# A change to a kernel

A Trainium2 kernel in raw Bass. Each change is traced through the code before it is run; then its result is given, and at the end why.

## The inputs

From the reference program:

~~~python
D_MODEL = 2048
BATCH = 1
SEQ = 256
DEPTH = 1
HEAD_DIM = 128
A_Q_HEADS = 8
A_KV_HEADS = 2
A_WINDOW = 128
A_BLOCK = 128
B_HEADS = 8
GRID_W = 64
B_WIN_R = 8
B_WIN_C = 16
B_QBLK_R = 8
B_QBLK_C = 16
D_FF = 5632
MACARON_W = 0.5
RMS_EPS = 1e-6
NEG_INF = -1e30
A_Q_W = A_Q_HEADS * HEAD_DIM
A_KV_W = A_KV_HEADS * HEAD_DIM
B_W = B_HEADS * HEAD_DIM
IN_PROJ_W = A_Q_W + 2 * A_KV_W + 3 * B_W + 2 * D_MODEL
kernel_name = "hybrid_window_gqa_natten2d_macaron"
_drawn_inputs = setup_inputs
def setup_inputs(seed: int = 0) -> dict:
    key = jax.random.key(seed)
    ks = jax.random.split(key, 20)
    f32 = jnp.float32
    def w(k, shape, fan_in):
        return jax.random.normal(k, shape, f32) * (fan_in ** -0.5)
    def gain(k):
        return 1.0 + 0.05 * jax.random.normal(k, (DEPTH, D_MODEL), f32)
    return {
        "x": jax.random.normal(ks[0], (BATCH, SEQ, D_MODEL), f32),
        "ffn1_pre_g": gain(ks[1]),
        "ffn1_w_in": w(ks[2], (DEPTH, D_MODEL, 2 * D_FF), D_MODEL),
        "ffn1_w_out": w(ks[3], (DEPTH, D_FF, D_MODEL), D_FF),
        "ffn1_post_g": gain(ks[4]),
        "mix_pre_g": gain(ks[5]),
        "w_in": w(ks[6], (DEPTH, D_MODEL, IN_PROJ_W), D_MODEL),
        "b_gate": 0.01 * jax.random.normal(ks[7], (DEPTH, 2 * D_MODEL), f32),
        "sink_a": jax.random.normal(ks[8], (DEPTH, A_Q_HEADS), f32),
        "rpb_b": 0.02 * jax.random.normal(ks[9], (DEPTH, B_HEADS, 2 * B_WIN_R - 1, 2 * B_WIN_C - 1), f32),
        "w_up_a": w(ks[10], (DEPTH, A_Q_W, D_MODEL), A_Q_W),
        "w_up_b": w(ks[11], (DEPTH, B_W, D_MODEL), B_W),
        "w_out": w(ks[12], (DEPTH, D_MODEL, D_MODEL), D_MODEL),
        "mix_post_g": gain(ks[13]),
        "ffn2_pre_g": gain(ks[14]),
        "ffn2_w_in": w(ks[15], (DEPTH, D_MODEL, 2 * D_FF), D_MODEL),
        "ffn2_w_out": w(ks[16], (DEPTH, D_FF, D_MODEL), D_FF),
        "ffn2_post_g": gain(ks[17]),
    }
def setup_inputs(seed=0):
    import zlib
    import numpy as np
    out = dict(_drawn_inputs(seed))
    spreads = {}
    factors = {'b_gate': 8.0, 'rpb_b': 6.602, 'ffn2_post_g': 3.582}
    for name, (base, spread) in spreads.items():
        noise = np.random.default_rng([zlib.crc32(name.encode()), seed]).standard_normal(out[name].shape)
        drawn = base * np.exp(spread * noise) if base else spread * noise
        out[name] = __import__('jax').numpy.asarray(drawn.astype(out[name].dtype))
    for name, factor in factors.items():
        out[name] = (out[name] * factor).astype(out[name].dtype)
    return out
~~~

## The kernel

This version passes the check below. Parts that the changes do not touch are left out, as marked.

~~~python
import concourse.bass as bass
from concourse import mybir
import numpy as np
F32 = mybir.dt.float32
F32R = mybir.dt.float32r
ALU = mybir.AluOpType
ACT = mybir.ActivationFunctionType
AX = mybir.AxisListType
P = 128
SEQ = 256
TT = SEQ // P
D = 2048
DC = D // P
DFF = 5632
FC = DFF // P
NB = 512
QK_BLOCKS = 9
GATE_BLOCKS = 2 * D // NB
A_Q, A_KV, B_H = 8, 2, 8
HD = 128
SCALE = HD ** -0.5
GRID_W, ROWS = 64, SEQ // 64
RPB_C = 31
RPB_USED = 2 * ROWS - 1
PADW = 2 * GRID_W - 1
EPS = 1e-6
RAW = 4
WS = 8
SKEW = 8
UNITS = 24
RPB_FIRST = 32
RPB_EVERY = 36
WARM = 16
FFN_IN_BLOCKS = 2 * DFF // NB
OUT_BLOCKS = D // NB
C_F1IN = 0
C_F1OUT = C_F1IN + FFN_IN_BLOCKS * DC
C_QKV = C_F1OUT + OUT_BLOCKS * FC
C_GATE = C_QKV + QK_BLOCKS * DC
C_UP = C_GATE + GATE_BLOCKS * DC
C_WOUT = C_UP + OUT_BLOCKS * 2 * A_Q
C_F2IN = C_WOUT + OUT_BLOCKS * DC
C_F2OUT = C_F2IN + FFN_IN_BLOCKS * DC
C_END = C_F2OUT + OUT_BLOCKS * FC
B_F1IN = 0
B_F1OUT = B_F1IN + FFN_IN_BLOCKS
B_QKV = B_F1OUT + OUT_BLOCKS
B_GATE = B_QKV + QK_BLOCKS
B_UP = B_GATE + GATE_BLOCKS
B_WOUT = B_UP + 2 * OUT_BLOCKS
B_F2IN = B_WOUT + OUT_BLOCKS
B_F2OUT = B_F2IN + FFN_IN_BLOCKS
B_END = B_F2OUT + OUT_BLOCKS
M_F1 = 0
M_MIX = FFN_IN_BLOCKS // 2
M_F2 = M_MIX + OUT_BLOCKS
Z_F1 = 0
Z_QK = FFN_IN_BLOCKS // 2
Z_MIX = Z_QK + 7
Z_F2 = Z_MIX + OUT_BLOCKS - 1
QK_HEADS = [(0, 4), (4, 4), (8, 2), (10, 4), (14, 4), (18, 4), (22, 4)]
SLOPES = [2.0 ** (-8.0 * (i + 1) / A_Q) for i in range(A_Q)]
def freed_before(b):
    return b // 2 * TT
def chunks_through(b):
    for first_b, first_c, chunks in ((B_F2OUT, C_F2OUT, FC), (B_F2IN, C_F2IN, DC), (B_WOUT, C_WOUT, DC), (B_UP, C_UP, 8),
                                     (B_QKV, C_QKV, DC), (B_F1OUT, C_F1OUT, FC), (B_F1IN, C_F1IN, DC)):
        if b >= first_b:
            return first_c + (b - first_b + 1) * chunks
def in_second_ring(c):
    return any(n - WS <= c < n or n + WS <= c < n + 2 * WS for n in (C_QKV, C_F2IN))
def slots_of(c):
    return 2 * WS if any(n - WS <= c < n + 2 * WS for n in (C_QKV, C_F2IN)) else WS
def roots_through(norm, t=0):
    return norm + norm // 2 + 1 + (t if norm % 2 else 0)
def unit_tile(u):
    if u < 2 * SKEW:
        return u % SKEW, range(u // SKEW, u // SKEW + 1)
    return u - SKEW, range(TT)
def layer_kernel(nc, x, ffn1_pre_g, ffn1_w_in, ffn1_w_out, ffn1_post_g, mix_pre_g, w_in, b_gate,
# ... lines 81 to 84 left out
    with ctx:
        at = [((nc.sbuf_base + 31) // 32) * 32]
        def place(name, shape, dt, offset=None):
            size = int(np.prod(shape[1:])) * 4
            if offset is None:
                size = -(-size // 32) * 32
                offset = at[0]
                at[0] += size
            return nc.alloc_sbuf_tensor_at(name, shape, dt, offset=offset), offset
        h, _ = place("h", [P, TT, D], F32)
        XH, _ = place("XH", [P, DC, SEQ], F32R)
        XL, o_xl = place("XL", [P, DC, SEQ], F32R)
        MH, o_m = place("MH", [P, FC, SEQ], F32R)
        ML, _ = place("ML", [P, FC, SEQ], F32R)
        raw, _ = place("raw", [P, RAW, 2, NB], F32)
        WH, _ = place("WH", [P, WS, NB], F32R)
        WL, _ = place("WL", [P, WS, NB], F32R)
# ... lines 102 to 104 left out
        gainT, _ = place("gainT", [P, 3 * DC], F32)
# ... lines 106 to 118 left out
        QT, _ = place("QT", [P, 26, SEQ], F32, o); o += 26 * SEQ * 4
        V, _ = place("V", [P, TT, 10 * HD], F32, o); o += TT * 10 * HD * 4
# ... lines 121 to 123 left out
        YH, _ = place("YH", [P, 8, 2, SEQ], F32R, o); o += 8 * 2 * SEQ * 4
# ... lines 125 to 129 left out
        EH, _ = place("EH", [P, WS, NB], F32R, o_m)
        EL, _ = place("EL", [P, WS, NB], F32R, o_m + FC * SEQ * 4)
# ... lines 132 to 137 left out
        Z, _ = place("Z", [P, TT, NB], F32, o_yl + 4096)
        Y, _ = place("Y", [P, TT, NB], F32, o_yl + 8192)
        Zmix, _ = place("Zmix", [P, TT, NB], F32, o_m)
        Ymix, _ = place("Ymix", [P, TT, NB], F32, o_m + 4096)
        zscr = nc.dram_tensor("turned_blocks", [TT * P * NB], F32)
        rscr = nc.dram_tensor("rpb_padded", [B_H * RPB_USED * GRID_W * PADW], F32)
        acc = ctx.enter_context(nc.psum_tensor("acc", [P, 4, NB], F32))
        tp = ctx.enter_context(nc.psum_tensor("tp", [P, 4, NB], F32))
        def weight_hi(c):
            return (EH if in_second_ring(c) else WH)[:, c % WS, :]
        def weight_lo(c):
            return (EL if in_second_ring(c) else WL)[:, c % WS, :]
        def turned(u):
            return tp[:, u % 4, 0:len(unit_tile(u)[1]) * P]
        def unit_of(x, u):
            c, tiles = unit_tile(u)
            return x[:, c, tiles[0] * P:(tiles[-1] + 1) * P]
        def sem(name):
            return ctx.enter_context(nc.semaphore(name))
        xT_landed = [sem(f"xT_landed{i}") for i in range(OUT_BLOCKS)]
        x_landed = [sem(f"x_landed{i}") for i in range(OUT_BLOCKS)]
        raw_landed = [sem(f"raw_landed{i}") for i in range(RAW)]
        gain_landed, sink_landed, post_gain_landed, gate_bias_landed, masks_landed = map(
            sem, ["gain_landed", "sink_landed", "post_gain_landed", "gate_bias_landed", "masks_landed"])
        rpb_landed = [sem(f"rpb_landed{i}") for i in range(B_H)]
        ident_ready, consts_ready, gain_ready, bias_ready = map(
            sem, ["ident_ready", "consts_ready", "gain_ready", "bias_ready"])
        pad_zeroed, pad_landed, pad_stored = map(sem, ["pad_zeroed", "pad_landed", "pad_stored"])
        hi_ready, lo_ready, chunk_done = sem("hi_ready"), sem("lo_ready"), sem("chunk_done")
        half_done = sem("half_done")
        acc_freed = [sem("acc_freed0"), sem("acc_freed1")]
        h_ready, xt_turned, xt_hi, xt_lo = map(sem, ["h_ready", "xt_turned", "xt_hi", "xt_lo"])
        squares_ready, ms_ready, rstd_ready = map(sem, ["squares_ready", "ms_ready", "rstd_ready"])
        m_ready, mt_turned, mt_hi, mt_lo = map(sem, ["m_ready", "mt_turned", "mt_hi", "mt_lo"])
        blocks_turned, blocks_stored, blocks_landed = map(sem, ["blocks_turned", "blocks_stored", "blocks_landed"])
        qt_act, qt_dve = map(sem, ["qt_act", "qt_dve"])
        scores_done, logits_ready, nmax_ready, exp_ready, prob_ready = map(
# ... lines 175 to 180 left out
        W1I, W1O, WIN, WOUT = ffn1_w_in[0], ffn1_w_out[0], w_in[0], w_out[0]
# ... lines 182 to 186 left out
        def _(sp):
            def store_blocks(z, units, di):
                sp.wait_ge(blocks_turned, TT * units + TT * di)
                sp.dma_start(zscr[:].rearrange("(t p f) -> p t f", t=TT, p=P), z[:, :, :]).then_inc(blocks_stored, 16)
            def fetch_blocks(y, units, di):
                sp.wait_ge(blocks_stored, 16 * units + 16 * di)
                for j in range(4):
                    src = bass.AP(zscr, j * P, [[NB, 32], [32 * NB, TT * 4], [1, P]])
                    sp.dma_start(y[32 * j:32 * j + 32, :, :].rearrange("p t (i f) -> p (t i) f", i=4), src).then_inc(blocks_landed, 16)
            def load(chunk, weights, chunks, col, more=0, units=None, di=0, at=0, z=Z, y=Y):
                for k in range(0, chunks, 2):
                    if units is not None and k == at:
                        store_blocks(z, units, di)
                    if units is not None and k == at + 4:
                        fetch_blocks(y, units, di)
                    piece = (chunk + k) // 2
                    if piece >= RAW:
                        sp.wait_ge(lo_ready, 2 * (piece - RAW) + 2 + more)
                    src = weights[k * P:(k + 2) * P, bass.ds(col, NB)].rearrange("(c p) n -> p c n", p=P)
                    sp.dma_start(raw[:, piece % RAW, :, :], src).then_inc(raw_landed[piece % RAW], 16)
            def ffn(c_in, c_out, wi, wo, z0, begun=0):
                if not begun:
                    load(c_in, wi, DC, 0)
                    begun = DC
                last = DFF // NB - 1
                load(c_in + begun, wi[(begun - DC) * P:, :], 2 * DC - begun, DFF)
                load(c_in + 2 * DC, wi, DC, NB)
                with sp.Fori(1, last) as i:
                    load(c_in + DC, wi, DC, i * NB + DFF, i * (2 * DC), z0, i)
                    load(c_in + 2 * DC, wi, DC, i * NB + NB, i * (2 * DC))
                load(c_out - DC, wi, DC, 2 * DFF - NB, 0, z0 + last)
                for b in range(OUT_BLOCKS):
                    if b == 0:
                        load(c_out, wo, FC, 0, 0, z0 + last + 1, 0, 16)
                    else:
                        load(c_out + b * FC, wo, FC, b * NB)
            sp.dma_start(gainsT[:, :], pre_gains).then_inc(gain_landed, 16)
            for j in range(OUT_BLOCKS):
                sp.dma_start(xT[:, 4 * j:4 * j + 4, :], x_turned[:, 4 * j:4 * j + 4, :]).then_inc(xT_landed[j], 16)
                load(C_F1IN + 2 * j, W1I[2 * j * P:, :], 2, 0)
            load(C_F1IN + 8, W1I[8 * P:, :], 4, 0)
            for j in range(2):
                sp.dma_start(h[:, :, j * NB:(j + 1) * NB], x_tiles[:, :, j * NB:(j + 1) * NB]).then_inc(x_landed[j], 16)
                load(C_F1IN + 12 + 2 * j, W1I[(12 + 2 * j) * P:, :], 2, 0)
            for j in range(2, 4):
                sp.dma_start(h[:, :, j * NB:(j + 1) * NB], x_tiles[:, :, j * NB:(j + 1) * NB]).then_inc(x_landed[j], 16)
                load(C_F1IN + DC + 2 * j - 4, W1I[(2 * j - 4) * P:, :], 2, DFF)
            ffn(C_F1IN, C_F1OUT, W1I, W1O, Z_F1, DC + 4)
            for b in range(QK_BLOCKS + GATE_BLOCKS):
                if 2 <= b < 2 + len(QK_HEADS):
                    load(C_QKV + b * DC, WIN, DC, b * NB, 0, Z_QK + b - 1)
                else:
                    load(C_QKV + b * DC, WIN, DC, b * NB)
            for u in range(OUT_BLOCKS):
                if u < 2:
                    load(C_UP + u * 16, UPA, 8, u * NB)
                else:
                    load(C_UP + u * 16, UPA, 8, u * NB, 0, Z_MIX + u - 1, 0, 0, Zmix, Ymix)
                load(C_UP + u * 16 + 8, UPB, 8, u * NB)
            load(C_WOUT, WOUT, DC, 0, 0, Z_F2, 0, 0, Zmix, Ymix)
            for b in range(1, OUT_BLOCKS):
                load(C_WOUT + b * DC, WOUT, DC, b * NB)
            ffn(C_F2IN, C_F2OUT, W2I, W2O, Z_F2)
            for t in range(TT):
                for j in range(OUT_BLOCKS):
                    sp.wait_ge(h_ready, (2 * TT + t) * OUT_BLOCKS + j + 1)
                    sp.dma_start(out_tiles[:, t, j * NB:(j + 1) * NB], h[:, t, j * NB:(j + 1) * NB]).then_inc(stored, 16)
            sp.wait_ge(stored, 16 * TT * OUT_BLOCKS)
        @block.gpsimd
        def _(pool):
            pool.memset(ident[:, :], 0.0).then_inc(ident_ready, 1)
            pool.wait_ge(ident_ready, 1)
            pool.affine_select(out=ident[:, :], in_=ident[:, :], compare_op=ALU.not_equal, fill=1.0, base=0,
                               pattern=[[-1, P]], channel_multiplier=1).then_inc(ident_ready, 1)
            pool.dma_start(sink[:, :], sink_a.broadcast_to([P, A_Q])).then_inc(sink_landed, 16)
            def inverse_root(n):
                pool.wait_ge(consts_ready, 1)
                pool.wait_ge(ms_ready, roots_through(n))
                pool.tensor_tensor(rstd[:, n, :], ms[:, n, :], neghalf[:, :], ALU.pow).then_inc(rstd_ready, 1)
            def inverse_root_of(n, t):
                pool.wait_ge(ms_ready, roots_through(n, t))
                pool.tensor_tensor(rstd[:, n, t:t + 1], ms[:, n, t:t + 1], neghalf[:, t:t + 1], ALU.pow).then_inc(rstd_ready, 1)
            inverse_root(0)
            pool.wait_ge(xt_lo, DC)
            pool.memset(rpad[:, :], 0.0).then_inc(pad_zeroed, 1)
            pool.wait_ge(pad_zeroed, 1)
# ... lines 273 to 284 left out
            for t in range(TT):
                inverse_root_of(1, t)
            pool.wait_ge(chunk_done, C_QKV)
            pool.dma_start(distA[:, :, :], alibi_dist.rearrange("(t p) k -> p t k", p=P)).then_inc(masks_landed, 16)
            pool.dma_start(maskB[:, :, :], natten_mask.rearrange("(t p) k -> p t k", p=P)).then_inc(masks_landed, 16)
            inverse_root(2)
            for hd in range(B_H):
                for r in range(ROWS):
                    pool.wait_ge(chunk_done, C_QKV + hd * DC + 12 + 4 * r)
                    half = slice((r % 2) * GRID_W, (r % 2 + 1) * GRID_W)
                    first = (hd * RPB_USED + ROWS - 1 - r) * GRID_W * PADW + GRID_W - 1
# ... lines 296 to 312 left out
            for t in range(TT):
                inverse_root_of(5, t)
        @block.scalar
        def _(act):
            def split_hi(c, more=0):
                if c % 2 == 0:
                    act.wait_ge(raw_landed[c // 2 % RAW], 16 * (c // 2 // RAW + 1) + more * (16 // (2 * RAW)))
                if c >= WS:
                    act.wait_ge(chunk_done, c - slots_of(c) + 1 + more)
                act.activation(weight_hi(c), raw[:, c // 2 % RAW, c % 2, :], ACT.Copy).then_inc(hi_ready, 1)
            def first_hi(c):
                act.wait_ge(xT_landed[c // 4], 16)
                act.activation(XH[:, c, :], xT[:, c, :], ACT.Copy, scale=gainT[:, c:c + 1]).then_inc(xt_hi, 1)
            def normed_hi(n, u):
                c = unit_tile(u)[0]
                act.wait_ge(xt_turned, UNITS * (n - 1) + u + 1)
                act.activation(unit_of(XH, u), turned(u), ACT.Copy,
                               scale=gainT[:, n * DC + c:n * DC + c + 1]).then_inc(xt_hi, 1)
            def squares_before(norm, j, t):
                count = TT * OUT_BLOCKS * norm + TT * j + t
                if count >= TT:
                    act.wait_ge(squares_ready, count - TT + 1)
            def h_square(n, j, t):
                if n:
                    act.wait_ge(h_ready, OUT_BLOCKS * (TT * (n - 1) + t) + j + 1)
                else:
                    act.wait_ge(x_landed[j], 16)
                squares_before(2 * n, j, t)
                act.activation(tmp[:, t, :], h[:, t, j * NB:(j + 1) * NB], ACT.Square,
                               accum_out=ssq[:, 2 * n, t, j:j + 1]).then_inc(squares_ready, 1)
            def silu_gate(b, norm, z_before=None, di=0):
                act.wait_ge(chunk_done, chunks_through(b) + 2 * DC * di)
                act.wait_ge(rstd_ready, roots_through(norm))
                if z_before is not None:
                    act.wait_ge(blocks_turned, TT * z_before + TT * di)
                for t in range(TT):
                    act.activation(tmp[:, t, :], acc[:, 2 * (b % 2) + t, :], ACT.Silu,
                                   scale=rstd[:, norm, t:t + 1]).then_inc(acc_freed[b % 2], 1)
            def turned_hi(dst, first):
                act.wait_ge(mt_turned, 2)
                for t in range(TT):
                    act.activation(dst[:, first:first + 4, t * P:(t + 1) * P],
                                   tp[:, t, :].rearrange("p (a b) -> p a b", a=4), ACT.Copy).then_inc(mt_hi, 1)
            def fetched_hi(y, z, dst, first, di=0):
                act.wait_ge(blocks_landed, 64 * (z + 1) + 64 * di)
                for t in range(TT):
                    act.activation(dst[:, bass.ds(first, 4), t * P:(t + 1) * P].rearrange("p a (i s) -> p a i s", i=4),
                                   y[:, t, :].rearrange("p (i a s) -> p a i s", i=4, a=4), ACT.Copy).then_inc(mt_hi, 1)
            def out_squares(b, norm, j):
                act.wait_ge(chunk_done, chunks_through(b))
                for t in range(TT):
                    squares_before(norm, j, t)
                    act.activation(tmp[:, t, :], acc[:, 2 * (b % 2) + t, :], ACT.Square,
                                   accum_out=ssq[:, norm, t, j:j + 1]).then_inc(squares_ready, 1)
            def half_squares(b, norm, t):
                if t == 0:
                    act.wait_ge(half_done, norm // 2 + 1)
                else:
                    act.wait_ge(chunk_done, chunks_through(b))
                squares_before(norm, OUT_BLOCKS - 1, t)
                act.activation(tmp[:, t, :], acc[:, 2 * (b % 2) + t, :], ACT.Square,
                               accum_out=ssq[:, norm, t, OUT_BLOCKS - 1:OUT_BLOCKS]).then_inc(squares_ready, 1)
            def enter(n, chunk, b_last):
                for c in range(WS):
                    split_hi(chunk + c)
                half_squares(b_last, 2 * n - 1, 0)
                for c in range(8, 11):
                    split_hi(chunk + c)
                for u in range(4):
                    normed_hi(n, u)
                half_squares(b_last, 2 * n - 1, 1)
                for u in range(4, 8):
                    normed_hi(n, u)
                split_hi(chunk + 11)
                for u in range(8, 12):
                    normed_hi(n, u)
                split_hi(chunk + 12)
                for u in range(12, 16):
                    normed_hi(n, u)
                for c in range(13, 15):
                    split_hi(chunk + c)
                for u in range(16, 20):
                    normed_hi(n, u)
                split_hi(chunk + 15)
                for j in range(OUT_BLOCKS):
                    for t in range(TT):
                        h_square(n, j, t)
                    normed_hi(n, 20 + j)
            def ffn(c_in, c_out, b_in, b_out, z0, norm, n):
                if n == 0:
                    for c in range(DC):
                        first_hi(c)
                        split_hi(c_in + c)
                        if c >= 14:
                            h_square(0, 0, c - 14)
                for c in range(DC):
                    split_hi(c_in + DC + c)
                    if n == 0 and c < 6:
                        h_square(0, c // TT + 1, c % TT)
                    if c == (14 if n == 0 else 8):
                        silu_gate(b_in, norm)
                for c in range(DC):
                    split_hi(c_in + 2 * DC + c)
                last = DFF // NB - 1
                with act.Fori(1, last) as i:
                    for c in range(DC):
                        split_hi(c_in + DC + c, i * (2 * DC))
                        if c == 5:
                            fetched_hi(Y, z0 - 1, MH, i * 4 - 4, i)
                        if c == 8:
                            silu_gate(b_in, norm, z0, i)
                    for c in range(DC):
                        split_hi(c_in + 2 * DC + c, i * (2 * DC))
                for c in range(DC):
                    split_hi(c_out - DC + c)
                    if c == 5:
                        fetched_hi(Y, z0 + last - 1, MH, 4 * last - 4)
                    if c == 8:
                        silu_gate(b_out - 2, norm, z0 + last)
                for b in range(OUT_BLOCKS):
                    for c in range(FC):
                        split_hi(c_out + b * FC + c)
                        if b == 0 and c == 22:
                            fetched_hi(Y, z0 + last, MH, 4 * last)
                        if b and c == 8:
                            out_squares(b_out + b - 1, norm + 1, b - 1)
            def copy_qt(q, first, k):
                act.wait_ge(blocks_landed, 64 * (Z_QK + q + 1))
                act.activation(QT[:, first:first + k, 0:P].rearrange("p a (i s) -> p a i s", i=4),
                               Y[:, 0, :].rearrange("p (i a s) -> p a i s", i=4, a=4)[:, 0:k, :, :], ACT.Copy).then_inc(qt_act, 1)
            def exps(n, hd, a_head):
                act.wait_ge(nmax_ready, n + 1)
                if a_head:
                    act.activation(esink[:, n, :], nmax[:, n, :], ACT.Exp, bias=sink[:, hd:hd + 1]).then_inc(exp_ready, 1)
                for t in range(TT):
                    act.activation(prob[n % 2][:, t, :], prob[n % 2][:, t, :], ACT.Exp, bias=nmax[:, n, t:t + 1],
                                   accum_out=psum_[:, n, t:t + 1]).then_inc(exp_ready, 1)
            def copy_probT(n):
                act.wait_ge(prob_turned, n + 1)
                if n:
                    act.wait_ge(y_done, n)
                act.activation(probT[:, :, :], tp[:, 1, :].rearrange("p (a b) -> p a b", a=TT),
                               ACT.Copy).then_inc(probT_ready, 1)
            def split_y_hi(n, hd, a):
                act.wait_ge(y_done, n + 1)
                act.activation(YH[:, hd, a, :], tp[:, 2, 0:SEQ], ACT.Copy).then_inc(y_hi, 1)
            def finish_heads(c, g):
                if c == 2:
                    split_y_hi(2 * g, g, 1)
                    copy_probT(2 * g + 1)
                if c == 5:
                    split_y_hi(2 * g + 1, g, 0)
            def sigmoids(u):
                for side in range(2):
                    b = B_GATE + side * OUT_BLOCKS + u
                    act.wait_ge(acc_freed[b % 2], freed_before(b) + TT)
                    for t in range(TT):
                        g = gates[:, t, side * D + u * NB:side * D + (u + 1) * NB]
                        act.activation(g, g, ACT.Sigmoid).then_inc(sig_ready, 1)
            act.wait_ge(ident_ready, 2)
            act.activation(neghalf[:, :], ident[:, 0:TT], ACT.Copy, scale=0.0, bias=-0.5).then_inc(consts_ready, 1)
            act.wait_ge(mt_lo, 1)
            ffn(C_F1IN, C_F1OUT, B_F1IN, B_F1OUT, Z_F1, 0, 0)
# ... lines 476 to 493 left out
            for u in range(OUT_BLOCKS):
                for c in range(16):
                    split_hi(C_UP + u * 16 + c)
                    if u == 0:
                        finish_heads(c, A_Q - 1)
                    if c == 10:
                        sigmoids(u)
                    if u >= 2 and c == 5:
                        fetched_hi(Ymix, Z_MIX + u - 2, XH, 4 * (u - 2))
            for b in range(OUT_BLOCKS):
                for c in range(DC):
                    split_hi(C_WOUT + b * DC + c)
                    if b and c == 8:
                        out_squares(B_WOUT + b - 1, 3, b - 1)
                    if b == 0 and c == 5:
                        fetched_hi(Ymix, Z_F2 - 1, XH, 8)
                    if b == 0 and c == 14:
                        turned_hi(XH, 12)
            enter(2, C_F2IN, B_F2IN - 1)
            ffn(C_F2IN, C_F2OUT, B_F2IN, B_F2OUT, Z_F2, 4, 2)
            for t in range(TT):
                half_squares(B_END - 1, 5, t)
        @block.vector
        def _(dve):
            steps = [0]
            def done(ins):
                steps[0] += 1
                ins.then_inc(dve_step, 1)
                dve.wait_ge(dve_step, steps[0])
            def split_lo(c, more=0):
                dve.wait_ge(hi_ready, c + 1 + more)
                dve.tensor_tensor(weight_lo(c), raw[:, c // 2 % RAW, c % 2, :],
                                  weight_hi(c).bitcast(F32), ALU.subtract).then_inc(lo_ready, 1)
            def first_lo(c):
                dve.wait_ge(xt_hi, c + 1)
                dve.scalar_tensor_tensor(out=XL[:, c, :], in0=xT[:, c, :], scalar=gainT[:, c:c + 1],
                                         in1=XH[:, c, :].bitcast(F32), op0=ALU.mult, op1=ALU.subtract).then_inc(xt_lo, 1)
            def normed_lo(n, u):
                c = unit_tile(u)[0]
                dve.wait_ge(xt_hi, DC + UNITS * (n - 1) + u + 1)
                dve.scalar_tensor_tensor(out=unit_of(XL, u), in0=turned(u),
                                         scalar=gainT[:, n * DC + c:n * DC + c + 1], in1=unit_of(XH, u).bitcast(F32),
                                         op0=ALU.mult, op1=ALU.subtract).then_inc(xt_lo, 1)
            def mean_square(norm):
                done(dve.reduce_sum(ms[:, norm, :], ssq[:, norm, :, :], AX.X))
                dve.tensor_scalar(ms[:, norm, :], ms[:, norm, :], 1.0 / D, EPS, ALU.mult, ALU.add).then_inc(ms_ready, 1)
            def mean_square_of(norm, t):
                dve.wait_ge(squares_ready, TT * OUT_BLOCKS * norm + TT * (OUT_BLOCKS - 1) + t + 1)
                done(dve.reduce_sum(ms[:, norm, t:t + 1], ssq[:, norm, t, :], AX.X))
                dve.tensor_scalar(ms[:, norm, t:t + 1], ms[:, norm, t:t + 1], 1.0 / D, EPS, ALU.mult, ALU.add).then_inc(ms_ready, 1)
            def gate_times_up(b, norm, di=0):
                dve.wait_ge(chunk_done, chunks_through(b) + 2 * DC * di)
                dve.wait_ge(acc_freed[(b - 1) % 2], freed_before(b - 1) + TT + 2 * di)
                dve.wait_ge(rstd_ready, roots_through(norm))
                for t in range(TT):
                    dve.scalar_tensor_tensor(out=tmp[:, t, :], in0=acc[:, 2 * (b % 2) + t, :],
                                             scalar=rstd[:, norm, t:t + 1], in1=tmp[:, t, :],
                                             op0=ALU.mult, op1=ALU.mult).then_inc(acc_freed[b % 2], 1)
                dve.wait_ge(acc_freed[b % 2], freed_before(b) + TT + 2 * di)
                turn_blocks(Z)
            def turn_blocks(z):
                for t in range(TT):
                    dve.transpose(z[:, t, :].rearrange("p (j a s) -> p a j s", j=4, a=4),
                                  tmp[:, t, :].rearrange("p (a j s) -> p a j s", a=4, j=4)).then_inc(blocks_turned, 1)
            def fetched_lo(y, j, hi, lo, first, di=0):
                for t in range(TT):
                    dve.wait_ge(mt_hi, TT * j + t + 1 + TT * di)
                    dve.tensor_tensor(lo[:, bass.ds(first, 4), t * P:(t + 1) * P].rearrange("p a (i s) -> p a i s", i=4),
                                      y[:, t, :].rearrange("p (i a s) -> p a i s", i=4, a=4),
                                      hi[:, bass.ds(first, 4), t * P:(t + 1) * P].bitcast(F32).rearrange("p a (i s) -> p a i s", i=4),
                                      ALU.subtract).then_inc(mt_lo, 1)
            def turned_lo(j, hi, lo, first):
                for t in range(TT):
                    dve.wait_ge(mt_hi, TT * j + t + 1)
                    dve.tensor_tensor(lo[:, first:first + 4, t * P:(t + 1) * P],
                                      tp[:, t, :].rearrange("p (a b) -> p a b", a=4),
                                      hi[:, first:first + 4, t * P:(t + 1) * P].bitcast(F32),
                                      ALU.subtract).then_inc(mt_lo, 1)
            def times_post_gain(b, n, j, gp, weight, t):
                dve.wait_ge(post_gain_landed, 16 * (n + 1))
                dve.wait_ge(squares_ready, TT * OUT_BLOCKS * (2 * n + 1) + TT * j + t + 1)
                dve.scalar_tensor_tensor(out=fg[:, t, j * NB:(j + 1) * NB], in0=acc[:, 2 * (b % 2) + t, :],
                                         scalar=weight, in1=gp[:, j * NB:(j + 1) * NB],
                                         op0=ALU.mult, op1=ALU.mult).then_inc(acc_freed[b % 2], 1)
            def block_times_post_gain(b, n, j, gp, weight):
                dve.wait_ge(chunk_done, chunks_through(b))
                for t in range(TT):
                    times_post_gain(b, n, j, gp, weight, t)
            def half_times_post_gain(b, n, gp, weight, t):
                if t == 0:
                    dve.wait_ge(half_done, n + 1)
                else:
                    dve.wait_ge(chunk_done, chunks_through(b))
                times_post_gain(b, n, OUT_BLOCKS - 1, gp, weight, t)
            def scaled(b_last, n, t):
                dve.wait_ge(acc_freed[(b_last - 1) % 2], freed_before(b_last - 1) + TT)
                dve.wait_ge(acc_freed[b_last % 2], freed_before(b_last) + t + 1)
                dve.wait_ge(rstd_ready, roots_through(2 * n + 1, t))
            def update_h(n, t, j):
                cols = slice(j * NB, (j + 1) * NB)
                dve.scalar_tensor_tensor(out=h[:, t, cols], in0=fg[:, t, cols],
                                         scalar=rstd[:, 2 * n + 1, t:t + 1], in1=h[:, t, cols],
                                         op0=ALU.mult, op1=ALU.add).then_inc(h_ready, 1)
            def enter(n, chunk, b_last, gp, weight):
                for c in range(WS):
                    split_lo(chunk + c)
                mean_square_of(2 * n - 1, 0)
                half_times_post_gain(b_last, n - 1, gp, weight, 0)
                split_lo(chunk + 8)
                scaled(b_last, n - 1, 0)
                for j in range(OUT_BLOCKS):
                    update_h(n - 1, 0, j)
                for u in range(4):
                    normed_lo(n, u)
                mean_square_of(2 * n - 1, 1)
                half_times_post_gain(b_last, n - 1, gp, weight, 1)
                for u in range(4, 6):
                    normed_lo(n, u)
                scaled(b_last, n - 1, 1)
                for j in range(OUT_BLOCKS):
                    update_h(n - 1, 1, j)
                    for u in range(2 * j + 6, 2 * j + 8):
                        if j < 3:
                            normed_lo(n, u)
                split_lo(chunk + 9)
                for u in range(12, 14):
                    normed_lo(n, u)
                split_lo(chunk + 10)
                for u in range(14, 16):
                    normed_lo(n, u)
                for c in range(11, 14):
                    split_lo(chunk + c)
                for u in range(16, 20):
                    normed_lo(n, u)
                for c in range(14, DC):
                    split_lo(chunk + c)
                for u in range(20, UNITS):
                    normed_lo(n, u)
                dve.wait_ge(squares_ready, TT * OUT_BLOCKS * (2 * n + 1))
                mean_square(2 * n)
            def ffn(c_in, c_out, b_in, b_out, m0, norm, n):
                if n == 0:
                    for c in range(DC):
                        first_lo(c)
                        split_lo(c_in + c)
                    for c in range(DC):
                        split_lo(c_in + DC + c)
                        if c == 8:
                            dve.wait_ge(squares_ready, TT * OUT_BLOCKS)
                            mean_square(0)
                else:
                    for c in range(DC):
                        split_lo(c_in + DC + c)
                for c in range(DC):
                    split_lo(c_in + 2 * DC + c)
                    if c == 8:
                        gate_times_up(b_in + 1, norm)
                last = DFF // NB - 1
                with dve.Fori(1, last) as i:
                    for c in range(DC):
                        split_lo(c_in + DC + c, i * (2 * DC))
                        if c == 5:
                            fetched_lo(Y, m0 - 1, MH, ML, i * 4 - 4, i)
                    for c in range(DC):
                        split_lo(c_in + 2 * DC + c, i * (2 * DC))
                        if c == 8:
                            gate_times_up(b_in + 1, norm, i)
                for c in range(DC):
                    split_lo(c_out - DC + c)
                    if c == 5:
                        fetched_lo(Y, m0 + last - 1, MH, ML, 4 * last - 4)
                for b in range(OUT_BLOCKS):
                    for c in range(FC):
                        split_lo(c_out + b * FC + c)
                        if b == 0 and c == 8:
                            gate_times_up(b_out - 1, norm)
                        if b == 0 and c == 22:
                            fetched_lo(Y, m0 + last, MH, ML, 4 * last)
                        if b and c == 8:
                            block_times_post_gain(b_out + b - 1, n, b - 1, gp_ffn, 0.5)
            def read_qkv(q):
# ... lines 675 to 678 left out
                for t in range(TT):
                    a, r = acc[:, 2 * (b % 2) + t, :], rstd[:, 2, t:t + 1]
                    if q in (0, 1, 3, 4):
                        dve.tensor_scalar(tmp[:, t, :], a, r, SCALE, ALU.mult, ALU.mult).then_inc(acc_freed[b % 2], 1)
                    elif q in (5, 6):
                        dve.tensor_scalar(tmp[:, t, :], a, r, None, ALU.mult).then_inc(acc_freed[b % 2], 1)
                    elif q == 2:
                        half = A_KV * HD
                        dve.tensor_scalar(tmp[:, t, 0:half], a[:, 0:half], r, None, ALU.mult)
                        dve.tensor_scalar(V[:, t, 0:half], a[:, half:2 * half], r, None, ALU.mult).then_inc(acc_freed[b % 2], 1)
                    else:
                        v0 = A_KV * HD + (q - 7) * NB
                        dve.tensor_scalar(V[:, t, v0:v0 + NB], a, r, None, ALU.mult).then_inc(acc_freed[b % 2], 1)
                if q < len(QK_HEADS):
                    dve.wait_ge(acc_freed[b % 2], freed_before(b) + TT)
                    turn_blocks(Z)
            def mask_bias(hd):
                dve.wait_ge(masks_landed, 32)
                dve.wait_ge(rpb_landed[hd], 16 * ROWS)
                dve.tensor_tensor(biasB[:, hd, :, :], biasB[:, hd, :, :], maskB[:, :, :], ALU.add).then_inc(bias_ready, 1)
            def copy_qt(q, first, k):
                dve.wait_ge(blocks_landed, 64 * (Z_QK + q + 1))
                dve.tensor_copy(QT[:, first:first + k, P:2 * P].rearrange("p a (i s) -> p a i s", i=4),
                                Y[:, 1, :].rearrange("p (i a s) -> p a i s", i=4, a=4)[:, 0:k, :, :]).then_inc(qt_dve, 1)
            def read_gate(g):
                b = B_GATE + g
                dve.wait_ge(chunk_done, chunks_through(b))
                dve.wait_ge(gate_bias_landed, 16 * TT * (g + 1))
                for t in range(TT):
                    o = gates[:, t, g * NB:(g + 1) * NB]
                    dve.scalar_tensor_tensor(out=o, in0=acc[:, 2 * (b % 2) + t, :], scalar=rstd[:, 2, t:t + 1], in1=o,
                                             op0=ALU.mult, op1=ALU.add).then_inc(acc_freed[b % 2], 1)
            def logits(n, hd, a_head):
                dve.wait_ge(scores_done, n + 1)
# ... lines 713 to 717 left out
                if a_head:
                    dve.scalar_tensor_tensor(out=prob[n % 2][:, :, :], in0=distA[:, :, :], scalar=-SLOPES[hd], in1=s,
                                             op0=ALU.mult, op1=ALU.add).then_inc(logits_ready, 1)
                else:
                    dve.tensor_tensor(prob[n % 2][:, :, :], s, biasB[:, hd, :, :], ALU.add).then_inc(logits_ready, 1)
                dve.wait_ge(logits_ready, n + 1)
                done(dve.reduce_max(smax[:, n, :], prob[n % 2][:, :, :], AX.X))
                if a_head:
                    dve.tensor_scalar(nmax[:, n, :], smax[:, n, :], sink[:, hd:hd + 1], -1.0, ALU.max, ALU.mult).then_inc(nmax_ready, 1)
                else:
                    dve.tensor_scalar(nmax[:, n, :], smax[:, n, :], -1.0, None, ALU.mult).then_inc(nmax_ready, 1)
            def probabilities(n, hd, a_head):
                dve.wait_ge(exp_ready, 5 * hd + (5 if a_head else 2))
                if a_head:
                    done(dve.tensor_tensor(psum_[:, n, :], psum_[:, n, :], esink[:, n, :], ALU.add))
                done(dve.reciprocal(rinv[:, n, :], psum_[:, n, :]))
                for t in range(TT):
                    dve.tensor_scalar(prob[n % 2][:, t, :], prob[n % 2][:, t, :], rinv[:, n, t:t + 1], None, ALU.mult).then_inc(prob_ready, 1)
            def split_y_lo(n, hd, a):
                dve.wait_ge(y_hi, n + 1)
                dve.tensor_tensor(YL[:, hd, a, :], tp[:, 2, 0:SEQ], YH[:, hd, a, :].bitcast(F32),
                                  ALU.subtract).then_inc(y_lo, 1)
            def mix_a(u):
                b = B_UP + 2 * u
                dve.wait_ge(chunk_done, chunks_through(b))
                dve.wait_ge(sig_ready, 2 * TT * (u + 1))
                for t in range(TT):
                    dve.tensor_tensor(tmp[:, t, :], acc[:, 2 * (b % 2) + t, :], gates[:, t, u * NB:(u + 1) * NB],
                                      ALU.mult).then_inc(acc_freed[b % 2], 1)
            def mix_b(u):
                b = B_UP + 2 * u + 1
                dve.wait_ge(chunk_done, chunks_through(b))
                for t in range(TT):
                    g = gates[:, t, D + u * NB:D + (u + 1) * NB]
                    dve.tensor_tensor(g, acc[:, 2 * (b % 2) + t, :], g, ALU.mult).then_inc(acc_freed[b % 2], 1)
                for x in (b - 1, b):
                    dve.wait_ge(acc_freed[x % 2], freed_before(x) + TT)
# ... lines 755 to 760 left out
            dve.wait_ge(gain_landed, 16)
            dve.tensor_copy(gainT[:, :], gainsT[:, :]).then_inc(mt_lo, 1)
            dve.wait_ge(mt_lo, 1)
            ffn(C_F1IN, C_F1OUT, B_F1IN, B_F1OUT, M_F1, 0, 0)
# ... lines 765 to 834 left out
        def _(pe):
            def half(c, b, t, hi, lo, first, last):
                a, tok = acc[:, 2 * (b % 2) + t, :], slice(t * P, (t + 1) * P)
                pe.matmul(a, hi[:, tok], weight_hi(c), start=first, stop=False)
                pe.matmul(a, hi[:, tok], weight_lo(c), start=False, stop=False)
                return pe.matmul(a, lo[:, tok], weight_hi(c), start=False, stop=last)
            def chunk(c, b, hi, lo, first, last, more=0):
                pe.wait_ge(lo_ready, c + 1 + more)
                for t in range(TT):
                    mm = half(c, b, t, hi, lo, first, last)
                mm.then_inc(chunk_done, 1)
# ... lines 846 to 858 left out
            def acc_free(b, di=0):
                if freed_before(b):
                    pe.wait_ge(acc_freed[b % 2], freed_before(b) + 2 * di)
            def turn_h(n, u):
                c, tiles = unit_tile(u)
                pe.wait_ge(h_ready, OUT_BLOCKS * (TT * (n - 1) + tiles[-1]) + c // 4 + 1)
                if u >= 4:
                    pe.wait_ge(xt_lo, DC + UNITS * (n - 1) + u - 3)
                for k, t in enumerate(tiles):
                    tr = pe.transpose(tp[:, u % 4, k * P:(k + 1) * P], h[:, t, c * P:(c + 1) * P], ident[:, :])
                tr.then_inc(xt_turned, 1)
            def first_block(c0, b):
                acc_free(b)
                for c in range(DC):
                    pe.wait_ge(xt_lo, c + 1)
                    chunk(c0 + c, b, XH[:, c, :], XL[:, c, :], c == 0, c == DC - 1)
            def enter(n, c0, b):
                units = DC + UNITS * (n - 1)
                acc_free(b)
                for c in range(SKEW):
                    pe.wait_ge(xt_lo, units + c + 1)
                    pe.wait_ge(lo_ready, c0 + c + 1)
                    half(c0 + c, b, 0, XH[:, c, :], XL[:, c, :], c == 0, False)
                    if c % 2:
                        turn_h(n, c + 3)
                        turn_h(n, c + 4)
                for c in range(SKEW):
                    pe.wait_ge(xt_lo, units + SKEW + c + 1)
                    half(c0 + c, b, 1, XH[:, c, :], XL[:, c, :], c == 0, False).then_inc(chunk_done, 1)
                    if c % 2:
                        turn_h(n, SKEW + c + 3)
                        turn_h(n, SKEW + c + 4)
                for c in range(SKEW, DC):
                    pe.wait_ge(xt_lo, units + SKEW + c + 1)
                    chunk(c0 + c, b, XH[:, c, :], XL[:, c, :], False, c == DC - 1)
                    if c % 2 and SKEW + c + 4 < UNITS:
                        turn_h(n, SKEW + c + 3)
                        turn_h(n, SKEW + c + 4)
            def turn_m():
                for t in range(TT):
                    for a in range(4):
                        tr = pe.transpose(tp[:, t, a * P:(a + 1) * P], tmp[:, t, a * P:(a + 1) * P], ident[:, :])
                tr.then_inc(mt_turned, 1)
            def ffn(c_in, c_out, b_in, b_out, m0, n):
                acc_free(b_in + 1)
                with pe.Fori(0, DFF // NB - 1) as i:
                    b = b_in + 1
                    for c in range(DC):
                        chunk(c_in + DC + c, b, XH[:, c, :], XL[:, c, :], c == 0, c == DC - 1, i * (2 * DC))
                    b = b_in + 2
                    acc_free(b, i)
                    for c in range(DC):
                        chunk(c_in + 2 * DC + c, b, XH[:, c, :], XL[:, c, :], c == 0, c == DC - 1, i * (2 * DC))
                last = DFF // NB - 1
                b = b_out - 1
                acc_free(b)
                for c in range(DC):
                    chunk(c_out - DC + c, b, XH[:, c, :], XL[:, c, :], c == 0, c == DC - 1)
                for j in range(OUT_BLOCKS - 1):
                    b = b_out + j
                    acc_free(b)
                    for c in range(FC):
                        if j == 0 and c == 0:
                            pe.wait_ge(mt_lo, 1 + TT * (m0 + last))
                        if j == 0 and c == 4 * last:
                            pe.wait_ge(mt_lo, 1 + TT * (m0 + last + 1))
                        chunk(c_out + j * FC + c, b, MH[:, c, :], ML[:, c, :], c == 0, c == FC - 1)
                skewed_block(c_out + (OUT_BLOCKS - 1) * FC, b_out + OUT_BLOCKS - 1, FC, MH, ML, n)
            def scores(n, qi, ki, bank):
                if n == 0:
                    pe.wait_ge(qt_act, len(QK_HEADS))
                    pe.wait_ge(qt_dve, len(QK_HEADS))
                if n >= 2:
                    pe.wait_ge(logits_ready, n - 1)
                for t in range(TT):
                    mm = pe.matmul(tp[:, bank, t * SEQ:(t + 1) * SEQ], QT[:, qi, t * P:(t + 1) * P], QT[:, ki, :],
                                   start=True, stop=True)
                mm.then_inc(scores_done, 1)
            def turn_prob(n):
                pe.wait_ge(prob_ready, TT * (n + 1))
                if n:
                    pe.wait_ge(probT_ready, n)
                for kt in range(TT):
                    for t in range(TT):
                        o = kt * SEQ + t * P
                        tr = pe.transpose(tp[:, 1, o:o + P], prob[n % 2][:, t, kt * P:(kt + 1) * P], ident[:, :])
                tr.then_inc(prob_turned, 1)
# ... lines 946 to 1008 left out
INPUTS = ["x", "ffn1_pre_g", "ffn1_w_in", "ffn1_w_out", "ffn1_post_g", "mix_pre_g", "w_in", "b_gate", "sink_a",
          "rpb_b", "w_up_a", "w_up_b", "w_out", "mix_post_g", "ffn2_pre_g", "ffn2_w_in", "ffn2_w_out", "ffn2_post_g"]
def window_constants():
    t = np.arange(SEQ)
    dist = np.abs(t[:, None] - t[None, :]).astype(np.float32)
    dist[dist > 128] = 1e33
    col = t % GRID_W
    start = np.clip(col - 8, 0, GRID_W - 16)
    inside = (col[None, :] >= start[:, None]) & (col[None, :] < start[:, None] + 16)
    return dist, np.where(inside, 0.0, -1e30).astype(np.float32)
def kernel(**inputs):
# ... lines 1020 to 1029 left out
    args = [nc.dram_tensor(n, a.shape, mybir.dt.from_np(a.dtype), kind="ExternalInput").ap() for n, a in arrays.items()]
    out = nc.dram_tensor("out_h", (1, SEQ, D), F32, kind="ExternalOutput").ap()
# ... lines 1032 to 1035 left out
~~~

## The check

Each version is built for the chip and then run in the instruction-level simulator with its race detector on. The run must end, and the outputs must be finite and agree with the reference within bounds. A version can fail by a data race, a semaphore race, a deadlock, NaN or inf, wrong values, a read of memory that it has not written, or a refusal by the build. The simulator fills memory that was never written with NaN and refuses most reads of bytes that still belong to an earlier tile.

## Change 1, to the kernel above

~~~diff
--- before.py
+++ after.py
@@ -28,6 +28,7 @@
 WS = 8
 SKEW = 8
 UNITS = 24
+LATE = 4
 RPB_FIRST = 32
 RPB_EVERY = 36
 WARM = 16
@@ -55,9 +56,11 @@
 M_MIX = FFN_IN_BLOCKS // 2
 M_F2 = M_MIX + OUT_BLOCKS
 Z_F1 = 0
-Z_QK = FFN_IN_BLOCKS // 2
+Z_N1 = FFN_IN_BLOCKS // 2
+Z_QK = Z_N1 + 1
 Z_MIX = Z_QK + 7
-Z_F2 = Z_MIX + OUT_BLOCKS - 1
+Z_N2 = Z_MIX + OUT_BLOCKS - 1
+Z_F2 = Z_N2 + 1
 QK_HEADS = [(0, 4), (4, 4), (8, 2), (10, 4), (14, 4), (18, 4), (22, 4)]
 SLOPES = [2.0 ** (-8.0 * (i + 1) / A_Q) for i in range(A_Q)]
 def freed_before(b):
@@ -152,6 +155,10 @@
         def unit_of(x, u):
             c, tiles = unit_tile(u)
             return x[:, c, tiles[0] * P:(tiles[-1] + 1) * P]
+        def by_tile(x):
+            return x.rearrange("p (t i s) -> p t i s", t=TT, i=4)
+        def late_turned(a):
+            return Y[:, :, :].rearrange("p t (i a s) -> p a t i s", i=4, a=4)[:, a, :, :, :]
         def sem(name):
             return ctx.enter_context(nc.semaphore(name))
         xT_landed = [sem(f"xT_landed{i}") for i in range(OUT_BLOCKS)]
@@ -209,7 +216,7 @@
                     load(c_in, wi, DC, 0)
                     begun = DC
                 last = DFF // NB - 1
-                load(c_in + begun, wi[(begun - DC) * P:, :], 2 * DC - begun, DFF)
+                load(c_in + begun, wi[(begun - DC) * P:, :], 2 * DC - begun, DFF, 0, z0 if z0 else None)
                 load(c_in + 2 * DC, wi, DC, NB)
                 with sp.Fori(1, last) as i:
                     load(c_in + DC, wi, DC, i * NB + DFF, i * (2 * DC), z0, i)
@@ -233,7 +240,9 @@
                 load(C_F1IN + DC + 2 * j - 4, W1I[(2 * j - 4) * P:, :], 2, DFF)
             ffn(C_F1IN, C_F1OUT, W1I, W1O, Z_F1, DC + 4)
             for b in range(QK_BLOCKS + GATE_BLOCKS):
-                if 2 <= b < 2 + len(QK_HEADS):
+                if b == 1:
+                    load(C_QKV + b * DC, WIN, DC, b * NB, 0, Z_N1 + 1)
+                elif 2 <= b < 2 + len(QK_HEADS):
                     load(C_QKV + b * DC, WIN, DC, b * NB, 0, Z_QK + b - 1)
                 else:
                     load(C_QKV + b * DC, WIN, DC, b * NB)
@@ -243,7 +252,7 @@
                 else:
                     load(C_UP + u * 16, UPA, 8, u * NB, 0, Z_MIX + u - 1, 0, 0, Zmix, Ymix)
                 load(C_UP + u * 16 + 8, UPB, 8, u * NB)
-            load(C_WOUT, WOUT, DC, 0, 0, Z_F2, 0, 0, Zmix, Ymix)
+            load(C_WOUT, WOUT, DC, 0, 0, Z_N2, 0, 0, Zmix, Ymix)
             for b in range(1, OUT_BLOCKS):
                 load(C_WOUT + b * DC, WOUT, DC, b * NB)
             ffn(C_F2IN, C_F2OUT, W2I, W2O, Z_F2)
@@ -325,8 +334,13 @@
                 act.activation(XH[:, c, :], xT[:, c, :], ACT.Copy, scale=gainT[:, c:c + 1]).then_inc(xt_hi, 1)
             def normed_hi(n, u):
                 c = unit_tile(u)[0]
-                act.wait_ge(xt_turned, UNITS * (n - 1) + u + 1)
+                act.wait_ge(xt_turned, (UNITS - LATE) * (n - 1) + u + 1)
                 act.activation(unit_of(XH, u), turned(u), ACT.Copy,
+                               scale=gainT[:, n * DC + c:n * DC + c + 1]).then_inc(xt_hi, 1)
+            def late_hi(n, a):
+                c = DC - LATE + a
+                act.wait_ge(blocks_landed, 64 * ((Z_N1 if n == 1 else Z_N2) + 1))
+                act.activation(by_tile(XH[:, c, :]), late_turned(a), ACT.Copy,
                                scale=gainT[:, n * DC + c:n * DC + c + 1]).then_inc(xt_hi, 1)
             def squares_before(norm, j, t):
                 count = TT * OUT_BLOCKS * norm + TT * j + t
@@ -397,7 +411,7 @@
                 for j in range(OUT_BLOCKS):
                     for t in range(TT):
                         h_square(n, j, t)
-                    normed_hi(n, 20 + j)
+                    late_hi(n, j)
             def ffn(c_in, c_out, b_in, b_out, z0, norm, n):
                 if n == 0:
                     for c in range(DC):
@@ -533,6 +547,17 @@
                 dve.wait_ge(xt_hi, DC + UNITS * (n - 1) + u + 1)
                 dve.scalar_tensor_tensor(out=unit_of(XL, u), in0=turned(u),
                                          scalar=gainT[:, n * DC + c:n * DC + c + 1], in1=unit_of(XH, u).bitcast(F32),
+                                         op0=ALU.mult, op1=ALU.subtract).then_inc(xt_lo, 1)
+            def turn_late(n):
+                dve.wait_ge(h_ready, TT * OUT_BLOCKS * n)
+                for t in range(TT):
+                    dve.transpose(Z[:, t, :].rearrange("p (j a s) -> p a j s", j=4, a=4),
+                                  h[:, t, D - NB:D].rearrange("p (a j s) -> p a j s", a=4, j=4)).then_inc(blocks_turned, 1)
+            def late_lo(n, a):
+                c = DC - LATE + a
+                dve.wait_ge(xt_hi, DC + UNITS * (n - 1) + UNITS - LATE + a + 1)
+                dve.scalar_tensor_tensor(out=by_tile(XL[:, c, :]), in0=late_turned(a),
+                                         scalar=gainT[:, n * DC + c:n * DC + c + 1], in1=by_tile(XH[:, c, :].bitcast(F32)),
                                          op0=ALU.mult, op1=ALU.subtract).then_inc(xt_lo, 1)
             def mean_square(norm):
                 done(dve.reduce_sum(ms[:, norm, :], ssq[:, norm, :, :], AX.X))
@@ -615,6 +640,7 @@
                     for u in range(2 * j + 6, 2 * j + 8):
                         if j < 3:
                             normed_lo(n, u)
+                turn_late(n)
                 split_lo(chunk + 9)
                 for u in range(12, 14):
                     normed_lo(n, u)
@@ -627,8 +653,8 @@
                     normed_lo(n, u)
                 for c in range(14, DC):
                     split_lo(chunk + c)
-                for u in range(20, UNITS):
-                    normed_lo(n, u)
+                for a in range(LATE):
+                    late_lo(n, a)
                 dve.wait_ge(squares_ready, TT * OUT_BLOCKS * (2 * n + 1))
                 mean_square(2 * n)
             def ffn(c_in, c_out, b_in, b_out, m0, norm, n):
@@ -891,7 +917,7 @@
                 for c in range(SKEW, DC):
                     pe.wait_ge(xt_lo, units + SKEW + c + 1)
                     chunk(c0 + c, b, XH[:, c, :], XL[:, c, :], False, c == DC - 1)
-                    if c % 2 and SKEW + c + 4 < UNITS:
+                    if c % 2 and SKEW + c + 4 < UNITS - LATE:
                         turn_h(n, SKEW + c + 3)
                         turn_h(n, SKEW + c + 4)
             def turn_m():
~~~

### Trace

1. The diff, hunk by hunk.
- Constants: `LATE = 4`, `Z_N1`, `Z_N2`; `Z_QK`, `Z_MIX`, `Z_F2` are renumbered.
- Helpers: `by_tile` (view of an XH/XL row), `late_turned` (view of Y).
- SP `ffn`: the first `load` gains `units = z0` when `z0` is non-zero.
- SP QKV loop: block 1 carries a store and a fetch with `Z_N1 + 1`.
- SP `C_WOUT`: `units` goes from `Z_F2` to `Z_N2`.
- ACT: `normed_hi` counts `UNITS - LATE` turns per norm; new `late_hi`; `enter` calls it instead of `normed_hi(n, 20 + j)`.
- DVE: `turn_late` writes Z from h and adds to `blocks_turned`; `late_lo` writes XL from Y; both are called in `enter`.
- PE `enter`: turns stop at unit 20.

2. The numbers. `FFN_IN_BLOCKS` = 22, so Z_N1 = 11, Z_QK = 12, Z_MIX = 19, Z_N2 = 22, Z_F2 = 23. Before the change they were Z_QK = 11, Z_MIX = 18, Z_F2 = 21. Turned blocks in order: FFN1 0..10, late 11, QK 12..18, mix 19..21, late 22, FFN2 from 23. Mix has three blocks here, because the fourth is taken by `turned_hi(XH, 12)` through tp.

3. Do the PE turns and their counts still agree? The loop at c = 1,3,5,7 turns 4..11, and the second turns 12..19. In the third, c = 9 gives 8+9+4 = 21, not below 20, so nothing is turned. With units 0..3, which are turned where lines are left out, that makes 20, matching `(UNITS - LATE) * (n - 1) + u + 1` for n = 2. `xt_hi` and `xt_lo` still rise by 24 per norm: 20 normed and 4 late. PE at c = 12 waits for `units + 21`, the first `late_lo`. These counts agree.

4. Is the late data right? `turn_late` reads `h[:, t, D - NB:D]`, which is chunks 12..15, in the same `p (a j s) -> p a j s` pattern as `turn_blocks`. `late_turned(a)` reads Y as `p t (i a s)`, as `fetched_hi` does, and `by_tile` writes t, i, s with s = 32, 256 columns in all. The wait `h_ready >= 8 * n` covers both tiles. The VectorE transpose works in 32x32 blocks, as the Trainium skill's Vector page states, and the DRAM trip rearranges those blocks. Operands are SBUF, with a `[P,1]` gain as the scalar: legal.

5. Can the first late block (n = 1) stall? SP, in QKV block 1 at k = 0, waits `blocks_turned >= 24`: 22 from FFN1 plus 2. DVE gives these after `update_h`, before `split_lo(chunk + 9)`. Pieces already issued for block 0 supply what precedes it. At k = 0 and 2 of block 1, the loads wait for `lo_ready` of the pieces four back, block-0 chunks up to 11. DVE splits all of 9..15 before any `late_lo`, and ACT performs `split_hi` through 15 before `late_hi`. The fetch at k = 4 then brings `blocks_landed` to 64 * 12, which `late_hi` awaits. No cycle.

6. Are Z, Y and zscr reused safely around block 11? Z's previous store was block 10. `fetched_hi` waited for its landing, which followed `blocks_stored`; through `mt_hi`, DVE's `fetched_lo` and the later matmuls precede `turn_late`. That covers zscr as well, since block 10's fetch had finished reading. Afterwards QK block 12 is turned only after `read_qkv`, whose opening lines are left out; but SP's fetch into Y follows a turn that needs accumulators finished by PE, which waited on every `late_lo`. The old Y is consumed by then on the printed path.

7. Do users of renumbered names agree? `copy_qt` waits `64 * (Z_QK + q + 1)`: q = 0 gives 64*13, block 12, and SP's `Z_QK + b - 1` at b = 2 is 13 units. Right. FFN uses `z0 = 23`: `fetched_hi(Y, z0 - 1, ..., i)` at i = 1 gives 64*24, block 23; `silu_gate` waits 46 turned plus 2 per trip. Right. SP's second-FFN first load uses units 23, block 22. Right.

8. The mix tail. SP, at u = 2 and 3, stores units Z_MIX+1 = 20 and 21, and at `C_WOUT` units Z_N2 = 22, block 21, into Ymix. On ACT, u = 2 fetches Z_MIX (64*20) and u = 3 fetches Z_MIX+1 (64*21). The third is
`if b == 0 and c == 5: fetched_hi(Ymix, Z_F2 - 1, XH, 8)`.
No hunk touches that line. Formerly Z_F2 - 1 = 20 = Z_MIX + 2, the third mix block. Now Z_F2 - 1 = 22 = Z_N2, the late block of the second entry. The wait is `blocks_landed >= 64 * 23 = 1472`.

9. What has landed by then? The third mix fetch at `C_WOUT` brings the sum to 64 * 22 = 1408. The next fetch is in `ffn(C_F2IN, ...)`: `load(c_in + begun, ..., z0)`, whose store waits `blocks_turned >= 46`. Before it turns 45 and 46 there is `turn_late(2)`, called in DVE's `enter(2)` after `scaled(...)` and `update_h`, which need the last WOUT block's accumulators and squares.

10. Could ACT be passed by? ACT is in-order and sits at c = 5 of WOUT block 0, having issued `split_hi` for chunks 0..5. Chunk 6 and onwards get no `hi_ready`, so `split_lo` on DVE stops, `lo_ready` stops, and PE's `chunk` waits at WOUT chunk 6. No WOUT block finishes, h is not updated a second time, `turn_late(2)` does not run, and `blocks_landed` remains at 1408. SP also cannot get through its loads: each piece waits `lo_ready` of the piece four back. The cycle is closed, on every schedule.

11. Could the left-out part of `mix_b` add blocks and make 1472 reachable? SP is the printed issuer of every increment of `blocks_landed` through `fetch_blocks`, and its order is printed in full for this stretch: 22 fetches up to `C_WOUT`. Turning more blocks would not add a fetch.

12. Weighing. The first late exchange, at n = 1, traces cleanly, and no unordered access was found ahead of the stop. The unmodified `Z_F2 - 1` now names a block that exists only after the work it gates. ACT, then DVE, PE and SP, wait for ever in the output projection of the mixer. The forecast is a deadlock, certain on any schedule.

Verdict before the run: it deadlocks (chance of passing: 3 in 100).

### Result

The version deadlocked.

~~~text
DeadlockException: Deadlock detected!
simulate(): machine quiescent with 49 timeline(s) still parked — deadlock:
  core 0 I-12043: parked on SemWait { wait: SyncWait { sync_type: semaphore, id: 145, ant_name: Some("m_ready"), wait_mode: sem_ge_imm, wait_value: Some(8), wait_reg: None }, receive_overhead_ns: 29 }
  core 0 I-12062:
~~~

## Trying a fix

Steps 8 to 10 found it: `Z_F2 - 1` asks for 1472 where mix block 21 lands at 1408. The cut message's `m_ready` wait for 8 sits in left-out lines, likely the stalled mix tail. A repair must name block 21; `Z_N2 - 1` does.

~~~diff
--- before.py
+++ after.py
@@ -521,5 +521,5 @@
                         out_squares(B_WOUT + b - 1, 3, b - 1)
                     if b == 0 and c == 5:
-                        fetched_hi(Ymix, Z_F2 - 1, XH, 8)
+                        fetched_hi(Ymix, Z_N2 - 1, XH, 8)
                     if b == 0 and c == 14:
                         turned_hi(XH, 12)
~~~

`Z_N2 - 1` is 21, so the wait becomes 64 * 22 = 1408, which the fetch at `C_WOUT` supplies. The second entry then turns block 22, and the other printed waits count from `Z_F2` = 23 correctly. The patch adds no write. The risk is what the stop hid: the late exchange at n = 2, where `Z` and `Y` share bytes with left-out placements, or a count in a left-out line. Passing is likely. Chance of passing: 87 in 100.

The patched version passed the check.

The run confirms the cause: with the wait at 1408 the simulated kernel ends with agreeing outputs; the patched version was not run on a chip. The patch cures the fault, adds no order and keeps the whole change. It does not settle which engine held the `m_ready` wait. Placing that wait in the mix tail, and saying that `Z` and `Y` share bytes with other placements, were guesses at left-out lines.

## Why change 1 failed

A wait for a count can end only if the producer reaches that count without needing anything that the waiter does after that wait. Here the code's own counts break this rule; the Trainium skill's page on debugging hangs lists unsatisfiable semaphore waits as a cause of kernel hangs, so a chip would hang too (not run). Before the change, no numbered block lay between the mix blocks and the second FFN, so `Z_F2 - 1` named the third mix block.

The trace in hindsight. The forecast of a deadlock was right, and steps 8 to 10 decided it.

Step 10's "PE's `chunk` waits at WOUT chunk 6" is unconfirmed: the place of the `m_ready` wait in the order is left out, and the cycle does not depend on it. Step 3 took units 0 to 3 from left-out lines, and step 6 leaned on `read_qkv`, partly left out. Steps 1 and 7 call the changed load in SP's `ffn` the first one; in the second FFN, where `begun` is 0, it is the second, after `load(c_in, wi, DC, 0)`. The verdict does not rest on it.

The result agrees with step 11. The patched version changes this one line, which bears out that both late exchanges and the other renumbered names raise no complaint in the simulator. Steps 5 and 6 traced the waits and the reuse of the buffers only for the exchange at n = 1; for n = 2 the passing run is the evidence.

To carry over. When a change inserts a numbered exchange into a running semaphore count and renumbers the constants, recompute every use of each constant, unchanged lines included: an expression such as `Z_F2 - 1` may have meant the last item before the insertion. Compare each wait with the total its producer can reach before it needs anything that the waiter does after that wait.
